# A change to a kernel

A Trainium2 kernel in Tile. Each change is traced through the code before it is run; then its result is given, and at the end why.

## The inputs

From the reference program:

~~~python
D_MODEL = 1024
BATCH = 1
SEQ = 1024
DEPTH = 2
N_A_LAYERS = DEPTH // 2
N_B_LAYERS = DEPTH - N_A_LAYERS
HG_HEADS = 8
HG_DIM = D_MODEL // HG_HEADS
HG_CHUNK = 32
SW_Q_HEADS = 16
SW_KV_HEADS = 4
SW_HEAD_DIM = D_MODEL // SW_Q_HEADS
SW_GROUP = SW_Q_HEADS // SW_KV_HEADS
SW_WINDOW = 128
REL_BUCKETS = 32
REL_MAX_DIST = 128
FFN_DIM = 2816
CONV_WIDTH = 3
ALPHA = (2.0 * DEPTH) ** 0.25
BETA = (8.0 * DEPTH) ** -0.25
LN_EPS = 1e-5
RMS_EPS = 1e-6
kernel_name = "yoco_hgrn2_swa_sink_convffn"
_drawn_inputs = setup_inputs
def setup_inputs(seed: int = 0) -> dict:
    key = jax.random.key(seed)
    ks = jax.random.split(key, 24)
    D, F = D_MODEL, FFN_DIM
    kv_dim = SW_KV_HEADS * SW_HEAD_DIM
    nrm = jax.random.normal
    x = nrm(ks[0], (BATCH, SEQ, D), jnp.float32)
    hgrn_w_in = nrm(ks[1], (N_A_LAYERS, D, 4 * D), jnp.float32) * D ** -0.5
    hgrn_w_in = hgrn_w_in.at[..., 2 * D:3 * D].multiply(BETA)
    hgrn_lb_logits = nrm(ks[2], (N_A_LAYERS + 1, D), jnp.float32) * 0.5
    hgrn_gnorm_w = 1.0 + 0.02 * nrm(ks[3], (N_A_LAYERS, HG_DIM), jnp.float32)
    hgrn_w_out = nrm(ks[4], (N_A_LAYERS, D, D), jnp.float32) * D ** -0.5 * BETA
    swa_w_q = nrm(ks[5], (N_B_LAYERS, D, D), jnp.float32) * D ** -0.5
    swa_sinks = nrm(ks[6], (N_B_LAYERS, SW_Q_HEADS), jnp.float32) * 0.5
    swa_w_out = nrm(ks[7], (N_B_LAYERS, D, D), jnp.float32) * D ** -0.5 * BETA
    shared_w_kv = nrm(ks[8], (D, 2 * kv_dim), jnp.float32) * D ** -0.5
    shared_w_kv = shared_w_kv.at[:, kv_dim:].multiply(BETA)
    rel_bias = nrm(ks[9], (REL_BUCKETS, SW_Q_HEADS), jnp.float32) * 0.5
    ffn_w_in = nrm(ks[10], (DEPTH, D, 2 * F), jnp.float32) * D ** -0.5 * BETA
    ffn_conv_w = nrm(ks[11], (DEPTH, CONV_WIDTH, 2 * F), jnp.float32) * CONV_WIDTH ** -0.5
    ffn_conv_b = nrm(ks[12], (DEPTH, 2 * F), jnp.float32) * 0.02
    ffn_w_out = nrm(ks[13], (DEPTH, F, D), jnp.float32) * F ** -0.5 * BETA
    ln_mix_g = 1.0 + 0.02 * nrm(ks[14], (DEPTH, D), jnp.float32)
    ln_mix_b = 0.02 * nrm(ks[15], (DEPTH, D), jnp.float32)
    ln_ffn_g = 1.0 + 0.02 * nrm(ks[16], (DEPTH, D), jnp.float32)
    ln_ffn_b = 0.02 * nrm(ks[17], (DEPTH, D), jnp.float32)
    return {"x": x, "hgrn_w_in": hgrn_w_in, "hgrn_lb_logits": hgrn_lb_logits,
            "hgrn_gnorm_w": hgrn_gnorm_w, "hgrn_w_out": hgrn_w_out,
            "swa_w_q": swa_w_q, "swa_sinks": swa_sinks, "swa_w_out": swa_w_out,
            "shared_w_kv": shared_w_kv, "rel_bias": rel_bias,
            "ffn_w_in": ffn_w_in, "ffn_conv_w": ffn_conv_w, "ffn_conv_b": ffn_conv_b,
            "ffn_w_out": ffn_w_out, "ln_mix_g": ln_mix_g, "ln_mix_b": ln_mix_b,
            "ln_ffn_g": ln_ffn_g, "ln_ffn_b": ln_ffn_b}
def setup_inputs(seed=0):
    import zlib
    import numpy as np
    out = dict(_drawn_inputs(seed))
    spreads = {}
    factors = {'hgrn_lb_logits': 4.483,
     'hgrn_gnorm_w': 25.717,
     'swa_sinks': 37.944,
     'rel_bias': 4.733,
     'ffn_conv_b': 8.0}
    for name, (base, spread) in spreads.items():
        noise = np.random.default_rng([zlib.crc32(name.encode()), seed]).standard_normal(out[name].shape)
        drawn = base * np.exp(spread * noise) if base else spread * noise
        out[name] = __import__('jax').numpy.asarray(drawn.astype(out[name].dtype))
    for name, factor in factors.items():
        out[name] = (out[name] * factor).astype(out[name].dtype)
    return out
~~~

## The kernel

This version passes the check below. Parts that the changes do not touch are left out, as marked.

~~~python
from contextlib import ExitStack, nullcontext
import numpy as np
import concourse.bass as bass
import concourse.tile as tile
from concourse import mybir
from concourse._compat import with_exitstack
from concourse.masks import make_identity
F32 = mybir.dt.float32
F32R = mybir.dt.float32r
U8 = mybir.dt.uint8
AF = mybir.ActivationFunctionType
ALU = mybir.AluOpType
P = 128
S = 1024
D = 1024
NB = S // P
KC = D // P
NH = 8
FF = 2816
NF = FF // P
ALPHA = float(4.0 ** 0.25)
LN_EPS = 1e-5
RMS_EPS = 1e-6
NEG = -3.0e38
BUCKETS = (list(range(16)) + [16] * 3 + [17] * 2 + [18] * 3 + [19] * 3 + [20] * 4 + [21] * 4
# ... lines 26 to 46 left out
class Order:
    def __init__(self):
        self.t = 0.0
        self.chains = []
    def spawn(self, gen, delay=0.0):
        task = [self.t + delay, gen]
        self.chains.append(task)
        return task
    def step(self, task):
        try:
            wait = next(task[1])
            task[0] = self.t + wait
        except StopIteration:
            task[1] = None
            self.chains.remove(task)
    def tick(self):
        for task in sorted(self.chains, key=lambda k: k[0]):
            if task[0] <= self.t:
                self.step(task)
    def finish(self, tasks):
        for task in tasks:
            while task[1] is not None:
                self.step(task)
@with_exitstack
def trunk(ctx: ExitStack, tc: tile.TileContext, a: dict, out: bass.AP):
    nc = tc.nc
    PS = bass.MemoryType.PSUM
    od = Order()
    EN = mybir.EngineType
    cp = ctx.enter_context(tc.tile_pool(name="cp", bufs=1))
    sm = ctx.enter_context(tc.tile_pool(name="sm", bufs=2))
    mmp = ctx.enter_context(tc.tile_pool(name="mmp", bufs=4, space=PS))
    axp = ctx.enter_context(tc.tile_pool(name="axp", bufs=2, space=PS))
    drp = ctx.enter_context(tc.tile_pool(name="drp", bufs=1, space=bass.MemoryType.DRAM))
    T = cp.tile([P, 2, KC, S], F32R, name="T")
    Y = cp.tile([P, 8, D], F32, name="Y")
    HL = cp.tile([P, 12, 1024], F32R, name="HL")
    ident = cp.tile([P, P], F32, name="ident")
    nhalf = cp.tile([P, 1], F32, name="nhalf")
    par = cp.tile([P, 81], F32, name="par")
    cwt = cp.tile([P, 2, 4, 2 * NF], F32, name="cwt")
    lbt = cp.tile([P, 2, NH], F32, name="lbt")
    msk = cp.tile([P, 8, P], U8, name="msk")
    ones = cp.tile([P, P], F32R, name="ones")
    h2d = drp.tile([P, 8, D], F32, name="h2d")
    ynd = drp.tile([P, 8, D], F32, name="ynd")
    gd = drp.tile([P, NF, S], F32, name="gd")
    rbd = drp.tile([16, P, 2 * P], F32, name="rbd")
    bsd = [drp.tile([P, FF // 256, 2, D], F32, name=f"bsd{l}") for l in range(2)]
    def psmm():
        return mmp.tile([P, 512], F32, name="psmm")
    def psax():
        return axp.tile([P, 1024], F32, name="psax")
    def urgent():
        return tc.high_priority(offset=300)
    ring = {"hl": 4, "raw": 0}
    tail, place = {}, {}
    def raw_tail(pool):
        tail["raw"] = [pool.tile([P, 1024], F32, name=f"raw{i}") for i in range(3)]
    def hl_at(i):
        return HL[:, 2 * i:2 * i + 2, :]
    def load(loads):
        raw = tail["raw"][ring["raw"] % 3]
        ring["raw"] += 1
        for view, src in loads(raw):
            nc.sync.dma_start(view, src)
        return raw
    def low_part(lo, src, hi, eng):
        make = lambda e: e.tensor_tensor(lo, src, hi.bitcast(F32), op=ALU.subtract)
        if isinstance(eng, list):
            eng.append(lambda: make(nc.vector))
        else:
            return make(eng or nc.vector)
    def split_into(hl, raw, eng=None):
        nc.scalar.copy(hl[:, 0], raw)
        low_part(hl[:, 1], raw, hl[:, 0], eng)
        return hl
    def split_raw(raw, eng=None):
        ring["hl"] += 1
        return split_into(hl_at((ring["hl"] - 1) % 6), raw, eng)
    def unit(loads, eng=None):
        return split_raw(load(loads), eng)
    def col_unit(w, c0, eng=None):
        wv = w.rearrange("(kc p) c -> p kc c", p=P)
        hl = unit(lambda r: [(r.rearrange("p (k c) -> p k c", k=KC), wv[:, :, c0:c0 + P])], eng)
        return hl.rearrange("p h (k c) -> p h k c", k=KC)
    def mm3(ps, st, mv, start, stop, n=512):
        nc.tensor.matmul(ps, st(0), mv(0), start=start, stop=False)
        nc.tensor.matmul(ps, st(0), mv(1), start=False, stop=False)
        nc.tensor.matmul(ps, st(1), mv(0), start=False, stop=stop)
        od.t += 3 * n / 2365.0
    def mm32(ps, lhsT, rhs, start=True, stop=True, cost=0.218, **kw):
        nc.tensor.matmul(ps, lhsT, rhs, start=start, stop=stop, **kw)
        od.t += cost
    def tr(ps, src):
        nc.tensor.transpose(ps, src, ident)
        od.t += 0.109
    def proj_T(hl, half, ps):
        for kc in range(KC):
            mm3(ps, lambda i: hl[:, i, kc, :], lambda i: T[:, i, kc, half * 512:(half + 1) * 512],
                kc == 0, kc == KC - 1)
            od.tick()
    def proj_tok(us, tp, ps):
        for i in range(2):
            for kc in range(KC):
                mm3(ps[:, i * 256:(i + 1) * 256], lambda j: T[:, j, kc, (2 * tp + i) * P:(2 * tp + i + 1) * P],
                    lambda j: us[kc // 4][:, j, kc % 4, :], kc == 0, kc == KC - 1, n=256)
                od.tick()
    def split(hi, lo, src, eng=None):
        nc.scalar.copy(hi, src)
        return low_part(lo, src, hi, eng)
    def split_scaled(hi, lo, src, scale):
        nc.scalar.activation(hi, src, AF.Copy, scale=scale)
        nc.vector.scalar_tensor_tensor(lo, src, scale, hi.bitcast(F32), op0=ALU.mult, op1=ALU.subtract)
    half_stats = {}
    def ln_half(tb, i):
        if tb not in half_stats:
            half_stats[tb] = sm.tile([P, 2, 6], F32, name="st", bufs=8)
        nc.vector.bn_stats(half_stats[tb][:, i, :], Y[:, tb, i * 512:(i + 1) * 512])
    def ln_stats(tb):
        st = half_stats.pop(tb)
        mv = sm.tile([P, 2], F32, name="mv")
        rs = sm.tile([P, 1], F32, name="rs")
        nc.vector.bn_aggr(mv, st)
        nc.vector.tensor_scalar(rs, mv[:, 1:2], 1.0, LN_EPS, op0=ALU.mult, op1=ALU.add)
        nc.gpsimd.tensor_tensor(rs, rs, nhalf, op=ALU.pow)
        return mv, rs
    def ln_normal(tb, on_scalar=False):
        y = Y[:, tb, :]
        mv, rs = ln_stats(tb)
        if on_scalar:
            ms = sm.tile([P, 1], F32, name="ms")
            nc.gpsimd.tensor_scalar(ms, mv[:, 0:1], -1.0, None, op0=ALU.mult)
            nc.gpsimd.tensor_tensor(ms, ms, rs, op=ALU.mult)
            nc.scalar.activation(y, y, AF.Identity, bias=ms, scale=rs)
            return
        for q in range(2):
            yq = y[:, q * 512:(q + 1) * 512]
            nc.vector.tensor_scalar(yq, yq, mv[:, 0:1], rs, op0=ALU.subtract, op1=ALU.mult)
    def ln_turn(tb, hf, gcol, bcol, banks, on_vector=0, halves=range(2)):
        for q in halves:
            ps = banks(q)
# ... lines 189 to 198 left out
    def ln_mid(tb, gcol, bcol):
        ln_normal(tb)
        yield 11.0 if tb < 4 else 9.0
        hf = place["hf"](tb)
        for q in range(2):
            ln_turn(tb, hf, gcol, bcol, lambda _: psax()[:, :512], 2, (q,))
            if q == 0:
                yield 1.2
        ts = slice(tb * P, (tb + 1) * P)
        split(T[:, 0, :, ts], T[:, 1, :, ts], hf)
    def ln_rows(tbs, rows, wait, spill):
        for tb in tbs:
            for h in range(2):
                y = Y[:, tb, h * 512:(h + 1) * 512]
                nc.vector.tensor_tensor(y, y, rows[0][h], op=ALU.mult)
                nc.gpsimd.tensor_tensor(y, y, rows[1][h], op=ALU.add)
            nc.sync.dma_start(spill[:, tb, :], Y[:, tb, :])
            yield wait
    def ln_last(tb, rows):
        y = Y[:, tb, :]
        mv, rs = ln_stats(tb)
        n = 1 if tb < NB - 1 else 2
        parts = [slice(h * D // n, (h + 1) * D // n) for h in range(n)]
        for hs in parts:
            nc.vector.scalar_tensor_tensor(y[:, hs], y[:, hs], mv[:, 0:1], rows[0][:, hs],
                                           op0=ALU.subtract, op1=ALU.mult)
        for hs in parts:
            nc.vector.scalar_tensor_tensor(y[:, hs], y[:, hs], rs, rows[1][:, hs], op0=ALU.mult, op1=ALU.add)
            nc.sync.dma_start(out[0, tb * P:(tb + 1) * P, hs], y[:, hs])
    def row_tiles(tiles, g, b):
        for r, v in zip(tiles, (g, b)):
            nc.sync.dma_start(r, bass.AP(tensor=v.tensor, offset=v.offset, ap=[[0, P], [1, D]]))
        return tiles
    def Y_to_T(h0, h1, t0, t1, eng=None):
        ts = slice(t0 * P, t1 * P)
        split(T[:, 0, h0:h1, ts], T[:, 1, h0:h1, ts], Y[:, h0:h1, ts], eng)
    def out_loads(rows, dh, kcs):
        return lambda r: [(r.rearrange("p (k c) -> p k c", c=512)[p0:p0 + n, i, :], src[:, dh * 512:(dh + 1) * 512])
                          for i, kc in enumerate(kcs) for p0, n, src in rows(kc)]
    def out_unit(rows, u, eng=None):
        hl = unit(out_loads(rows, 0, (2 * u, 2 * u + 1)), eng)
        return [hl[:, :, :512], hl[:, :, 512:]]
    def out_late(us, rows, u, TX):
        raw = load(out_loads(rows, 1, (2 * u, 2 * u + 1)))
        place = TX[:, u // 2].rearrange("p h k n -> p (h k n)")[:, u % 2 * 2048:(u % 2 + 1) * 2048]
        pair = place.rearrange("p (b h n) -> p h b n", b=2, h=2)
        split(pair[:, 0], pair[:, 1], raw.rearrange("p (b n) -> p b n", b=2))
        for b in range(2):
            us.append(place[:, b * 1024:(b + 1) * 1024].rearrange("p (h n) -> p h n", h=2))
    def out_part(ps, us, tb, kcs, first=0, last=KC - 1):
        for kc in kcs:
            mm3(ps, lambda j: T[:, j, kc, tb * P:(tb + 1) * P], lambda j: us[kc][:, j, :], kc == first, kc == last)
            od.tick()
# ... lines 252 to 255 left out
        for tb, ps in enumerate(begun):
# ... lines 257 to 280 left out
    sub, add = ALU.subtract, ALU.add
    tt = nc.vector.tensor_tensor
    def piece(j):
        t = HL[:, j, :] if j < 12 else tail["R"][:, j - 12, :]
        return t.rearrange("p (h n) -> p h n", h=2)
    class Up:
        def __init__(self, l, pool, rx):
            self.l, self.rx = l, rx
            self.wv = a["ffn_w_in"][l].rearrange("(kc p) c -> p kc c", p=P)
            self.TX = pool.tile([P, 3, 2, 4, 512], F32R, name="TX")
            self.W, self.raw, self.pieces = {}, {}, 0
        def ln(self, tb, gcol, bcol):
# ... lines 293 to 316 left out
            split(self.TX[:, :2, 0, :, ts], self.TX[:, :2, 1, :, ts], pair)
        def weights(self, fc):
            self.weight_load(fc)
            self.weight_sums(fc)
# ... lines 321 to 337 left out
        def weight_sums(self, fc):
            blocks, r1, r2 = self.raw.pop(fc)
            b11, b21, b12, b22 = r1[:, 0], r1[:, 1], r2[:, 0], r2[:, 1]
            ws = self.W[fc]
            split(ws[6][:, :512], ws[6][:, 512:], b22)
            tt(b11, b12, b11, op=sub)
            tt(b12, b22, b12, op=sub)
            tt(b22, b22, b11, op=sub)
            tt(b21, b21, b22, op=sub)
            split(blocks(1, 0), blocks(1, 1), r1)
            split(blocks(2, 0), blocks(2, 1), r2)
        def product(self, p, fc, ps):
            TX = self.TX
# ... lines 351 to 427 left out
    class Down:
        H = NF // 2
        ORDER = [1, 2, 5, 6, 7, 3, 4]
        def __init__(self, l, raw):
            self.last = l == 1
            self.w, self.sums, self.tasks, self.ahead = a["ffn_w_out"][l], bsd[l], [], []
            self.raw = list(raw)
        def begin(self, pool, banks):
            self.banks = banks
            self.R = pool.tile([P, 2, self.H, 512], F32, name="R")
            n = len(self.ahead) % 3
            self.raw = self.raw[:3 - n] + [pool.tile([P, 1024], F32, name="rd")] + self.raw[3 - n:]
        def block_a(self, dst, k, ar, ac):
            nc.sync.dma_start(dst, gd[:, ac * self.H + k, ar * 512:(ar + 1) * 512])
        def block_b(self, dst, k, br, bc):
            f0 = (br * self.H + k) * P
            nc.sync.dma_start(dst, self.w[f0:f0 + P, bc * 512:(bc + 1) * 512])
        def sum_b(self, dst, k, t):
            i, j = {1: (0, 0), 3: (0, 1), 4: (1, 0), 2: (1, 1)}[t]
            nc.sync.dma_start(dst, self.sums[:, k, i, j * 512:(j + 1) * 512])
        def operands(self, i, k):
            p = self.ORDER[i]
            R = self.R[:, :, k, :] if i > 1 else None
# ... lines 451 to 480 left out
            slots = {3: [10, 11, 12, 13, 14, 2, 7, 8, 9, 0, 1], 4: [6, 3, 4, 5, 2, 0, 1, 6, 3, 4, 5]}
            j = slots[p][k] if p in slots and not self.last else (i * self.H + k) % 15
            j = (j + 4) % 7 if j < 7 else j
            if j < 6:
# ... lines 485 to 492 left out
        def evacuate(self, p, tb, ps, ln):
            lo, hi = [Y[:, t, :].rearrange("p (h n) -> p h n", h=2) for t in (tb, tb + 4)]
            both = ps.unsqueeze(1).to_broadcast([P, 2, 512])
            if p == 1:
                for y in (lo, hi):
                    nc.vector.scalar_tensor_tensor(y, y, ALPHA, both, op0=ALU.mult, op1=ALU.add)
            elif p in (6, 7):
                tt(hi, hi, both, op=add)
            for y in {2: [lo[:, 0]], 5: [lo[:, 1], hi[:, 1]], 6: [lo[:, 1]], 3: [lo[:, 1]], 4: [hi[:, 0]]}.get(p, []):
                tt(y, y, ps, op=add)
            if p in (2, 3, 4, 7):
                ln_half(tb if p in (2, 3) else tb + 4, 0 if p in (2, 4) else 1)
            if p in (3, 4):
                task = ln(tb if p == 3 else tb + 4, self)
                if task is not None:
                    self.tasks.append(od.spawn(task))
        def product(self, i, ln):
            p, H = self.ORDER[i], self.H
            banks = self.banks[i % 2]
            hls, late = dict(enumerate(self.ahead)) if i == 0 else {}, H - (4 if p == 4 or self.last and p == 3 else 5)
            if self.last and p == 4:
                late = 0
            held = []
            steps = [(k, tb) for k in range(late) for tb in range(4)]
            for k, tb in steps + [(k, tb) for tb in range(4) for k in range(late, H)]:
                if k not in hls:
                    hls[k] = self.operands(i, k)
                hl = hls[k]
# ... lines 521 to 523 left out
                if k == H - 1:
                    if i < 2:
                        self.later.append(lambda p=p, tb=tb: self.evacuate(p, tb, banks[tb], ln))
                    elif self.last and p == 3:
                        held.append(tb)
                        if tb > 1:
                            self.evacuate(p, held.pop(0), banks[tb - 2], ln)
# ... lines 531 to 535 left out
        def run(self, mid_rows, end_rows, ln):
            self.later = []
            rows = row_tiles([self.free_rows(3 + j) for j in range(2)], *mid_rows)
            def shift(tb, r, op):
                if r is rows[0]:
                    nc.sync.dma_start(Y[:, tb, :], ynd[:, tb, :])
                tt(Y[:, tb, :], Y[:, tb, :], r, op=op)
            for tb in (0, 4, 1, 5, 2, 6, 3, 7):
                for r, op in zip(rows, (ALU.mult, add)):
                    self.later.append(lambda tb=tb, r=r, op=op: shift(tb, r, op))
            for i in range(7):
                for n, _ in enumerate(self.product(i, ln)):
                    if n % 4 == 3 and 44 * i + n > 8 and self.later:
                        self.later.pop(0)()
                    if i == 5 and n == 20 and end_rows is not None:
                        row_tiles([self.free_rows(j) for j in range(2)], *end_rows)
            return self.tasks
        def free_rows(self, j):
            return self.R[:, 0, 2 * j:2 * j + 2, :].rearrange("p a n -> p (a n)")
    x = a["x"][0]
    w_in = a["hgrn_w_in"][0]
    w_iv = w_in.rearrange("(kc p) c -> p kc c", p=P)
    hgrn_pool = tc.tile_pool(name="hp", bufs=1, reuse_waits="tile")
    with tc.tile_pool(name="t", bufs=1, reuse_waits="tile") as raws, hgrn_pool as hp:
        raw_tail(raws)
        def ig_load(h, u):
            return load(lambda r: [(r.rearrange("p (k g c) -> p k g c", k=4, g=2)[:, :, g, :],
                                    w_iv[:, 4 * u:4 * u + 4, (2 + g) * D + h * P:(2 + g) * D + (h + 1) * P])
                                   for g in range(2)])
        def ig_split(raw, eng=None):
            return split_raw(raw, eng).rearrange("p h (k c) -> p h k c", k=4)
        VG = {}
        def ig_block(h, us, tp):
            if tp == 0:
                VG[h] = (hp.tile([P, NB, P], F32, name="V"), hp.tile([P, NB, P], F32, name="G"))
            V, G = VG[h]
            ps = psmm()
            proj_tok(us, tp, ps)
            pv = ps.rearrange("p (t g c) -> p t g c", t=2, g=2)
            ts = slice(2 * tp, 2 * tp + 2)
            nc.scalar.copy(V[:, ts, :], pv[:, :, 0, :])
            nc.scalar.activation(G[:, ts, :], pv[:, :, 1, :], AF.Sigmoid)
            return nc.vector.tensor_tensor(G[:, ts, :], G[:, ts, :], pv[:, :, 1, :], op=ALU.mult)
        nc.gpsimd.memset(nhalf, -0.5)
        make_identity(nc, ident)
        one = hp.tile([P, P], F32, name="one")
        nc.gpsimd.memset(one, 1.0)
        nc.gpsimd.tensor_copy(ones, one)
        A = hp.tile([P, NB, P], F32, name="A")
        nc.gpsimd.memset(A, 0.0)
        with tc.tile_pool(name="ep", bufs=1, reuse_waits="tile") as ep:
            pr = ep.tile([81, P], F32, name="pr")
            def x_load(tb):
                nc.sync.dma_start(Y[:, tb, :], x[tb * P:(tb + 1) * P, :])
            def x_block(tb):
                ps = psax()
                for kc in range(KC):
                    tr(ps[:, kc * P:(kc + 1) * P], Y[:, tb, kc * P:(kc + 1) * P])
                ts = slice(tb * P, (tb + 1) * P)
                split(T[:, 0, :, ts], T[:, 1, :, ts], ps.rearrange("p (k t) -> p k t", k=KC))
            def x_pair(tb):
                yield 0.0
                x_block(tb)
                yield 0.5
                x_block(tb + 1)
            warm = sm.tile([P, 1], F32, name="warm")
            nc.scalar.copy(warm, nhalf)
            with tc.manual_schedule(engines={EN.PE, EN.SP, EN.Activation, EN.DVE}):
                x_load(0)
                raw0 = ig_load(0, 0)
                x_load(1)
                raw1 = ig_load(0, 1)
                for tb in range(2, 4):
                    x_load(tb)
                us = [ig_split(raw0, nc.gpsimd)]
                x_block(0)
                x_block(1)
                us.append(ig_split(raw1))
                ahead = od.spawn(x_pair(2), 2.0)
                ig_block(0, us, 0)
                od.finish([ahead])
                for i, n in enumerate(("hgrn_lb_logits", "ln_mix_g", "ln_mix_b", "ln_ffn_g", "ln_ffn_b")):
                    nc.sync.dma_start(pr[16 * i:16 * (i + 1), :], a[n].rearrange("r (k p) -> (r k) p", p=P))
                nc.sync.dma_start(pr[80:81, :], a["hgrn_gnorm_w"])
                for tb in range(4, NB):
                    x_load(tb)
            for tp in range(1, NB // 2 - 1):
                ahead = od.spawn(x_pair(2 * tp + 2), 2.0)
                ig_block(0, us, tp)
                od.finish([ahead])
            mf = hp.tile([P, 8, P], F32, name="kd")
            nc.sync.dma_start(mf, a["masks"])
            nc.vector.tensor_copy(msk, mf)
            ps = psmm()
            nc.tensor.transpose(ps[:, :81], pr, ident[:81, :81])
            nc.vector.tensor_copy(par, ps[:, :81])
            lm = ep.tile([P, NH], F32, name="lm")
            le = ep.tile([P, 2, NH], F32, name="le")
# ... lines 634 to 636 left out
            nc.scalar.activation(le, le, AF.Exp)
            nc.vector.tensor_tensor(lm, le[:, 0, :], le[:, 1, :], op=ALU.add)
            nc.vector.reciprocal(lm, lm)
            nc.vector.tensor_tensor(lbt[:, 0, :], le[:, 0, :], lm, op=ALU.mult)
            nc.vector.tensor_scalar(lbt[:, 1, :], lbt[:, 0, :], -1.0, 1.0, op0=ALU.mult, op1=ALU.add)
            ig_block(0, us, NB // 2 - 1)
        def conv_params():
            yield 30.0
            for l in range(2):
                for k in range(2):
                    cr = hp.tile([88, P], F32, name="cr", bufs=2)
                    for j in range(2):
                        q = 2 * k + j
                        src = a["ffn_conv_w"][l, q] if q < 3 else a["ffn_conv_b"][l]
                        nc.scalar.dma_start(cr[44 * j:44 * (j + 1), :], src.rearrange("(c p) -> c p", p=P))
                    ps = psmm()
                    nc.tensor.transpose(ps[:, :88], cr, ident[:88, :88])
                    nc.vector.tensor_copy(cwt[:, l, 2 * k:2 * k + 2, :],
                                          ps[:, :88].rearrange("p (a b) -> p a b", a=2))
                    yield 0.0
            rb = hp.tile([32, 16], F32, name="rb")
            nc.scalar.dma_start(rb, a["rel_bias"])
            oh = hp.tile([32, 2 * P], F32, name="oh")
            nc.scalar.dma_start(oh, a["onehot"])
            yield 0.0
            ps = psmm()
            nc.tensor.matmul(ps[:16, :2 * P], rb, oh, start=True, stop=True)
            rl = hp.tile([16, 2 * P], F32, name="rl")
            nc.vector.tensor_copy(rl, ps[:16, :2 * P])
            nc.scalar.dma_start(rbd, rl.unsqueeze(1).to_broadcast([16, P, 2 * P]))
        params = od.spawn(conv_params())
        def qf_units(h):
            return [col_unit(w_in, g * D + h * P) for g in range(2)]
        def qf(h, hq, hf):
            qs = hp.tile([P, S], F32, name="qs")
            fg = hp.tile([P, S], F32, name="fg")
            kp = hp.tile([P, S], F32, name="kp")
            for half in range(2):
                ts = slice(half * 512, (half + 1) * 512)
                ps = psmm()
                proj_T(hf, half, ps)
                nc.scalar.activation(fg[:, ts], ps, AF.Sigmoid)
                nc.vector.tensor_scalar(fg[:, ts], fg[:, ts], lbt[:, 1, h:h + 1], lbt[:, 0, h:h + 1],
                                        op0=ALU.mult, op1=ALU.add)
                nc.vector.tensor_scalar(kp[:, ts], fg[:, ts], -1.0, 1.0, op0=ALU.mult, op1=ALU.add)
                ps = psmm()
                proj_T(hq, half, ps)
                nc.scalar.activation(qs[:, ts], ps, AF.Sigmoid)
                last = nc.vector.tensor_tensor(qs[:, ts], qs[:, ts], ps, op=ALU.mult)
            return qs, fg, kp, last
        def recur(h, qs, fg, kp):
            qp = hp.tile([P, S], F32, name="qp")
            tot = hp.tile([P, S], F32, name="tot")
            def products(raw, name):
                hl = hp.tile([P, 2, raw.shape[1]], F32R, name=name)
                split(hl[:, 0, :], hl[:, 1, :], raw)
                return hl
            def column_sums(hl):
                ps = psax()
                n = hl.shape[2] // 512
                for j in range(n):
                    for k in range(2):
                        mm32(ps[:, j * 512:(j + 1) * 512], ones, hl[:, k, j * 512:(j + 1) * 512], k == 0, k == 1, 0.217)
                return ps
            def place(dst, mask, src):
                nc.vector.copy_predicated(dst, mask.unsqueeze(1).to_broadcast(list(dst.shape)), src)
            def scores(mi):
                ps = psax()
                for c in range(NB):
                    cs = slice(c * P, (c + 1) * P)
                    mm32(ps[:, cs], kp[:, cs], qp[:, cs])
                return lambda: place(A, msk[:, mi, :], ps.rearrange("p (c t) -> p c t", c=NB))
            level = [fg, 0]
            def update(i):
                m = 1 << i
                nb = S // (2 * m)
                Tm, off = level
                qv = qp.rearrange("p (b u m) -> p b u m", u=2, m=m)
                kv = kp.rearrange("p (b u m) -> p b u m", u=2, m=m)
                tv = Tm[:, off:off + 2 * nb].rearrange("p (b u) -> p b u", u=2)
                nc.vector.tensor_tensor(qv[:, :, 1, :], qv[:, :, 1, :],
                                        tv[:, :, 0:1].to_broadcast([P, nb, m]), op=ALU.mult)
                nc.gpsimd.tensor_tensor(kv[:, :, 0, :], kv[:, :, 0, :],
                                        tv[:, :, 1:2].to_broadcast([P, nb, m]), op=ALU.mult)
                noff = 0 if i == 0 else off + 2 * nb
                nc.vector.tensor_tensor(tot[:, noff:noff + nb], tv[:, :, 0], tv[:, :, 1], op=ALU.mult)
                level[:] = tot, noff
            yield 0.0
            r0 = hp.tile([P, S], F32, name="St")
            nc.gpsimd.tensor_tensor(r0, qs, kp, op=ALU.mult)
            p0 = products(r0, "p0")
            nc.vector.tensor_tensor(qp, qs, fg, op=ALU.mult)
            r1 = hp.tile([P, S // 2], F32, name="kd")
            nc.vector.tensor_tensor(r1, kp[:, 0::2], qp[:, 1::2], op=ALU.mult)
            p1 = products(r1, "p1")
            update(0)
            r2 = hp.tile([P, 2, S // 4, 2], F32, name="og")
            for j in range(2):
                nc.vector.tensor_tensor(r2[:, j], kp[:, j::4].unsqueeze(2).to_broadcast([P, S // 4, 2]),
                                        qp.rearrange("p (b u) -> p b u", u=4)[:, :, 2:], op=ALU.mult)
            yield 8.0 if h == NH - 1 else 5.0
            ps = column_sums(p0)
            place(A, msk[:, 0, :], ps.rearrange("p (c t) -> p c t", c=NB))
            ps = column_sums(p1)
            place(A[:, :, 1::2], msk[:, 1, 1::2], ps[:, :512].rearrange("p (c t) -> p c t", c=NB))
            p2 = products(r2.rearrange("p j b u -> p (j b u)"), "p0")
            update(1)
            yield 3.0
            ps = column_sums(p2)
# ... lines 746 to 749 left out
            for i in range(2, 7):
# ... lines 751 to 753 left out
                else:
                    ps = psax()
                    pv = ps.rearrange("p (c t) -> p c t", c=NB)
                    for c in range(NB):
                        for b in range(P // (2 * m)):
                            o = 2 * m * b
                            mm32(ps[o:o + m, c * P + o + m:c * P + o + 2 * m],
                                 kp[:, c * P + o:c * P + o + m],
                                 qp[:, c * P + o + m:c * P + o + 2 * m], cost=0.056 * m / 32,
                                 tile_position=(0, o))
                    def put():
                        for b in range(P // (2 * m)):
                            o = 2 * m * b
                            nc.scalar.copy(A[o:o + m, :, o + m:o + 2 * m], pv[o:o + m, :, o + m:o + 2 * m])
                update(i)
                put()
                yield 2.2
            off = level[1]
            ps = psax()
            for c in range(NB):
                cs = slice(c * P, (c + 1) * P)
                tr(ps[:, cs], kp[:, cs])
            kd = hp.tile([P, S], F32, name="kd")
            nc.scalar.copy(kd, ps)
            yield 2.2
            V, G = VG[h]
# ... lines 780 to 783 left out
            St = hp.tile([P, NB, P], F32, name="St")
            for c in range(NB - 1):
# ... lines 786 to 788 left out
                else:
                    nc.vector.scalar_tensor_tensor(St[:, c + 1, :], St[:, c, :], tot[:, off + c:off + c + 1], pc,
                                                   op0=ALU.mult, op1=ALU.add)
            yield 2.6
            ps = psax()
# ... lines 794 to 798 left out
            og = hp.tile([P, NB, P], F32, name="og")
            ss = sm.tile([P, NB], F32, name="ss")
            pv = ps.rearrange("p (c t) -> p c t", c=NB)
            for c in range(NB):
                nc.scalar.activation(og[:, c, :], pv[:, c, :], AF.Square, accum_out=ss[:, c:c + 1])
            nc.gpsimd.tensor_scalar(ss, ss, 1.0 / P, RMS_EPS, op0=ALU.mult, op1=ALU.add)
            nc.gpsimd.tensor_tensor(ss, ss, nhalf.to_broadcast([P, NB]), op=ALU.pow)
            nc.vector.tensor_tensor(og, pv, G, op=ALU.mult)
            nc.vector.tensor_tensor(og, og, ss.unsqueeze(2).to_broadcast([P, NB, P]), op=ALU.mult)
            values_done[0] = h
            yield 8.0
            ps = psax()
            for c in range(NB):
                tr(ps[:, c * P:(c + 1) * P], og[:, c, :])
            if h < NH - 1:
                nc.scalar.activation(Y[:, h, :], ps, AF.Copy, scale=par[:, 80:81])
            else:
                for t in range(0, NB, 2):
                    ts = slice(t * P, (t + 2) * P)
                    split_scaled(T[:, 0, h, ts], T[:, 1, h, ts], ps[:, ts], par[:, 80:81])
        pairs = FF // 256
        loads_at = {i: i for i in range(20)} | {22: 20, 25: 21}
        stage_no = [-1]
        def sum_rows(i):
            j = 4 + 2 * (i % 2) if i < 20 else 6
            return Y[:, j:j + 2, :]
        def sums_begin():
            stage_no[0] += 1
            i = loads_at.get(stage_no[0] - 2)
            if i is not None:
                nc.sync.dma_start(bsd[i // pairs][:, i % pairs, :, :], sum_rows(i))
            i = loads_at.get(stage_no[0])
            if i is not None:
                for r in range(2):
                    row = (r * pairs + i % pairs) * P
                    nc.sync.dma_start(sum_rows(i)[:, r, :], a["ffn_w_out"][i // pairs][row:row + P, :])
        def sums_end(last):
            i = loads_at.get(stage_no[0] - 1)
            if i is not None:
                blocks = sum_rows(i).rearrange("p a (b n) -> p a b n", b=2)
                (b11, b12), (b21, b22) = [(blocks[:, r, 0], blocks[:, r, 1]) for r in range(2)]
                with tc.issue_after(last.ins):
                    tt(b11, b12, b11, op=sub)
                    tt(b12, b22, b12, op=sub)
                    tt(b22, b22, b11, op=sub)
                    tt(b21, b21, b22, op=sub)
        values_done = [-1]
        lead = [0, 3, 2, 2, 2, 2, 1, 1]
        with tc.manual_schedule(engines={EN.PE, EN.SP}):
            *q, _ = qf(0, *qf_units(0))
            qfs = qf_units(1)
            task = od.spawn(recur(0, *q))
            for h in range(1, NH):
                *nq, last = qf(h, *qfs)
                us = [ig_split(ig_load(h, u)) for u in range(2)]
                if h < NH - 1:
                    qfs = qf_units(h + 1)
                sums_begin()
                sums_end(last)
                for tp in range(NB // 2):
                    if tp == lead[h]:
                        od.finish([task])
                        task = od.spawn(recur(h, *nq))
                    sums_begin()
                    sums_end(ig_block(h, us, tp))
        od.finish([params])
        wo = a["hgrn_w_out"][0]
        rows1 = lambda k: [(0, P, wo[k * P:(k + 1) * P, :])]
        for half in range(2):
            for h in range(0, NH - 1, 2):
                Y_to_T(h, min(h + 2, NH - 1), 4 * half, 4 * half + 4)
        us = []
        for u in range(4):
            us += out_unit(rows1, u)
        begun = []
        for tb in range(4):
            begun.append(psmm())
            out_part(begun[tb], us, tb, range(KC - 1))
        while values_done[0] < NH - 1:
            od.step(task)
        ps = psax()
        for tb in range(4, 6):
            begun.append(ps[:, (tb - 4) * 512:(tb - 3) * 512])
            out_part(begun[tb], us, tb, range(KC - 1))
        od.finish([task])
    def ffn(l, begun, us, rows, resid, gcol, bcol, end_rows, ln):
        with tc.tile_pool(name=f"t{l}", bufs=1, reuse_waits="tile") as pool:
            tail["R"] = pool.tile([P, 3, 1024], F32R, name="HT")
            tail["raw"] = [pool.tile([P, 1024], F32, name=f"rx{i}") for i in range(3)]
            down = Down(l, tail["raw"])
            with tc.tile_pool(name=f"u{l}", bufs=1, reuse_waits="tile") as pu:
                up = Up(l, pu, tail["raw"])
                lns = out_proj(us, begun, rows, resid, up, lambda tb: up.ln(tb, gcol, bcol))
                up.run(lns, down)
            with tc.tile_pool(name=f"d{l}", bufs=1, reuse_waits="tile") as pd:
                down.begin(pd, up.pairs)
                place["hf"] = lambda tb: down.free_rows(2 + tb % 2).rearrange("p (k t) -> p k t", k=KC)
                return down.run((a["ln_mix_g"][l], a["ln_mix_b"][l]), end_rows, ln)
    def ln_next(tb, down):
        return ln_mid(tb, 48, 64)
    lns = ffn(0, begun, us, rows1, lambda tb: x[tb * P:(tb + 1) * P, :], 16, 32, None, ln_next)
    with (tc.tile_pool(name="ta", bufs=1, reuse_waits="tile") as raws,
          tc.tile_pool(name="at", bufs=1, reuse_waits="tile") as at):
        raw_tail(raws)
        Kh = at.tile([P, 2, 2, S], F32R, name="Kh")
        tri = at.tile([P, 2, P], F32, name="tri")
        nc.scalar.dma_start(tri, a["tri"])
        sk = at.tile([P, 16], F32, name="sk")
        nc.scalar.dma_start(sk, bass.AP(tensor=a["swa_sinks"].tensor, offset=0, ap=[[0, P], [1, 16]]))
        place["hf"] = lambda tb: at.tile([P, KC, P], F32, name="q", bufs=3)
        rows = []
        for v in (a["ln_ffn_g"][0], a["ln_ffn_b"][0]):
            rows.append([at.tile([P, 512], F32, name="X", bufs=4) for _ in range(2)])
            for h in range(2):
                nc.sync.dma_start(rows[-1][h], bass.AP(tensor=v.tensor, offset=v.offset + h * 512,
                                                       ap=[[0, P], [1, 512]]))
        wkv = a["shared_w_kv"]
        wkvv = wkv.rearrange("(kc p) c -> p kc c", p=P)
        Kl = at.tile([P, 2, S], F32R, name="Kl")
        Vt = at.tile([P, NB, 256], F32, name="Vt")
        khl, uv = [], []
        for c in range(2):
            hl = split_into(hl_at(4 + c), load(lambda r: [(r.rearrange("p (k c) -> p k c", k=KC),
                                                       wkvv[:, :, c * P:(c + 1) * P])]))
            khl.append(hl.rearrange("p h (k c) -> p h k c", k=KC))
        for u in range(2):
            hl = split_into(hl_at(u), load(lambda r: [(r.rearrange("p (k c) -> p k c", k=4),
                                                           wkvv[:, 4 * u:4 * u + 4, 256:512])]))
            uv.append(hl.rearrange("p h (k c) -> p h k c", k=4))
        def k_part(half):
            ts = slice(half * 512, (half + 1) * 512)
            for c in range(2):
                ps = psmm()
                proj_T(khl[c], half, ps)
                for e in range(2):
                    es, os = slice(64 * e, 64 * e + 64), slice(64 - 64 * e, 128 - 64 * e)
                    hi = Kh[es, c, e, ts]
                    nc.scalar.copy(hi, ps[es])
                    nc.vector.tensor_tensor(Kl[es, c, ts], ps[es], hi.bitcast(F32), op=ALU.subtract)
                    nc.scalar.copy(Kh[os, c, e, ts], ps[es])
        nsk = at.tile([P, 16], F32, name="nsk")
        nc.gpsimd.tensor_scalar(nsk, sk, -1.0, None, op0=ALU.mult)
        def v_part(tp):
            ps = psmm()
            proj_tok(uv, tp, ps)
            nc.scalar.copy(Vt[:, 2 * tp:2 * tp + 2, :], ps.rearrange("p (a b) -> p a b", a=2))
        wq = a["swa_w_q"][0].rearrange("(kc p) (h e) -> p kc h e", p=P, e=64)
        W0 = at.tile([P, 2, 4, P], F32, name="W0")
        bfs = {}
        def bias_load(c):
            pp, r = divmod(c, 4)
            bfs[c] = at.tile([P, 2, P], F32, name="bf", bufs=3)
            nc.sync.dma_start(bfs[c], bass.AP(tensor=rbd.tensor, offset=rbd.offset + (8 * pp + r) * 2 * P * P + P - 1,
                                              ap=[[2 * P - 1, P], [8 * P * P, 2], [1, P]]))
        lows = []
        def q_unit(c):
            bias_load(c)
            pp, r = divmod(c, 4)
            ring["hl"] = (2, 3, 4, 5, 0, 1, 4, 5)[c]
            hl = unit(lambda t: [(t.rearrange("p (k g e) -> p k g e", k=KC, g=2)[:, :, g, :],
                                  wq[:, :, 8 * pp + 4 * g + r, :]) for g in range(2)], lows)
            return hl.rearrange("p h (k c) -> p h k c", k=KC)
        def q_proj(hl):
            qs, done = [], []
            yield qs, done
            for half in range(2):
                q = at.tile([P, 2, 512], F32R, name="q", bufs=3)
# ... lines 966 to 975 left out
        def q_split(q, ps):
            for e in range(2):
                es, os = slice(64 * e, 64 * e + 64), slice(64 - 64 * e, 128 - 64 * e)
                nc.scalar.activation(q[es, e, :], ps[es], AF.Copy, scale=0.125)
                nc.vector.scalar_tensor_tensor(q[os, e, :], ps[es], 0.125, q[es, e, :].bitcast(F32),
                                               op0=ALU.mult, op1=ALU.subtract)
        def attend(c, bp, q):
# ... lines 983 to 994 left out
            X = at.tile([P, 2, 2, P], F32, name="X", bufs=4)
# ... lines 996 to 1007 left out
            nm = sm.tile([P, 2, 2], F32, name="nm")
            se = sm.tile([P, 2, 2], F32, name="se")
            dn = sm.tile([P, 2, 2], F32, name="dn")
# ... lines 1011 to 1029 left out
            W = W0 if bp % 2 else Y[:, NB - 1, :].rearrange("p (k g s) -> p k g s", k=2, g=4)
# ... lines 1031 to 1050 left out
        def rows2(k):
            pp, r = divmod(k, 4)
            return [(64 * e, 64, wo2[(8 * pp + 4 * e + r) * 64:(8 * pp + 4 * e + r + 1) * 64, :]) for e in range(2)]
# ... lines 1054 to 1073 left out
        def make_lows():
            while lows:
                lows.pop(0)()
        flight = []
        with tc.manual_schedule(engines={EN.PE, EN.Activation, EN.DVE, EN.Pool}):
# ... lines 1079 to 1098 left out
            nc.scalar.activation(sm.tile([P, 1], F32, name="warm"), nhalf, AF.Exp)
# ... lines 1100 to 1155 left out
    def ln_end(tb, down):
        ln_last(tb, [down.free_rows(j) for j in range(2)])
    ffn(1, begun, us, rows2, lambda tb: h2d[:, tb, :], 24, 40, (a["ln_ffn_g"][1], a["ln_ffn_b"][1]), ln_end)
_INS = ["x", "hgrn_w_in", "hgrn_lb_logits", "hgrn_gnorm_w", "hgrn_w_out", "swa_w_q", "swa_sinks", "swa_w_out",
        "shared_w_kv", "rel_bias", "ffn_w_in", "ffn_conv_w", "ffn_conv_b", "ffn_w_out",
        "ln_mix_g", "ln_mix_b", "ln_ffn_g", "ln_ffn_b"]
def build(arrays):
    import concourse.bacc as bacc
    nc = bacc.Bacc("TRN2", target_bir_lowering=False, num_devices=1, dynamic_dma_scratch_size=1024)
    aps = {n: nc.dram_tensor(f"in_{n}_dram", v.shape, mybir.dt.from_np(v.dtype), kind="ExternalInput").ap()
           for n, v in arrays.items()}
    out = nc.dram_tensor("out_0_dram", (1, S, D), F32, kind="ExternalOutput").ap()
    with tile.TileContext(nc) as tc, tc.manual_schedule(engines={mybir.EngineType.PE}):
        trunk(tc, aps, out)
    return nc
def kernel(**inputs):
    from concourse.bass_utils import run_bass_kernel_spmd
    arrays = {n: np.ascontiguousarray(inputs[n]) for n in _INS}
    arrays.update(constant_arrays())
    nc = build(arrays)
    r = run_bass_kernel_spmd(nc, [{f"in_{n}_dram": v for n, v in arrays.items()}], core_ids=[0])
    return r.results[0]["out_0_dram"]
~~~

## The check

Each version is built for the chip and then run in the instruction-level simulator with its race detector on. The run must end, and the outputs must be finite and agree with the reference within bounds. A version can fail by a data race, a semaphore race, a deadlock, NaN or inf, wrong values, a read of memory that it has not written, or a refusal by the build. The simulator fills memory that was never written with NaN and refuses most reads of bytes that still belong to an earlier tile. Tile gives a tile its slot at its first write; tiles of one tag take their slots in the order in which the code first writes them, while other ready work may be reordered; a deadlock over slots is found when the kernel is built. The race detector takes semaphore waits and drains, with what follows from them, as order. Queue order serves between TensorE's matmuls and transposes, except in the row-tile case below; on another engine it does not order a compute instruction's write after an earlier compute instruction's read, whatever the distance. It also counts as data races, when nothing orders them, two engines on one PSUM bank and 32-partition quadrant, reads included; two matmuls from different row tiles of one tiling mode into one bank and quadrant; and two Pool instructions in which different Q7 cores both read or both write the same 16 partitions, the cores being counted from each operand's start partition. A wait on an engine's compute instruction covers its earlier compute instructions. Most reads of SBUF or PSUM bytes last written under another tensor's name are refused, padding included.

## Change 1, to the kernel above

~~~diff
--- before.py
+++ after.py
@@ -574,8 +574,8 @@
             pv = ps.rearrange("p (t g c) -> p t g c", t=2, g=2)
             ts = slice(2 * tp, 2 * tp + 2)
             nc.scalar.copy(V[:, ts, :], pv[:, :, 0, :])
-            nc.scalar.activation(G[:, ts, :], pv[:, :, 1, :], AF.Sigmoid)
-            return nc.vector.tensor_tensor(G[:, ts, :], G[:, ts, :], pv[:, :, 1, :], op=ALU.mult)
+            act = nc.scalar.activation(G[:, ts, :], pv[:, :, 1, :], AF.Sigmoid)
+            return act, nc.vector.tensor_tensor(G[:, ts, :], G[:, ts, :], pv[:, :, 1, :], op=ALU.mult)
         nc.gpsimd.memset(nhalf, -0.5)
         make_identity(nc, ident)
         one = hp.tile([P, P], F32, name="one")
@@ -665,25 +665,28 @@
             nc.vector.tensor_copy(rl, ps[:16, :2 * P])
             nc.scalar.dma_start(rbd, rl.unsqueeze(1).to_broadcast([16, P, 2 * P]))
         params = od.spawn(conv_params())
-        def qf_units(h):
-            return [col_unit(w_in, g * D + h * P) for g in range(2)]
-        def qf(h, hq, hf):
+        def qf_load(h, g):
+            wv = w_in.rearrange("(kc p) c -> p kc c", p=P)
+            c0 = g * D + h * P
+            return load(lambda r: [(r.rearrange("p (k c) -> p k c", k=KC), wv[:, :, c0:c0 + P])])
+        def qf_split(raw):
+            return split_raw(raw).rearrange("p h (k c) -> p h k c", k=KC)
+        def qf(h, weights):
             qs = hp.tile([P, S], F32, name="qs")
             fg = hp.tile([P, S], F32, name="fg")
             kp = hp.tile([P, S], F32, name="kp")
             for half in range(2):
                 ts = slice(half * 512, (half + 1) * 512)
                 ps = psmm()
-                proj_T(hf, half, ps)
+                proj_T(weights["f"], half, ps)
                 nc.scalar.activation(fg[:, ts], ps, AF.Sigmoid)
-                nc.vector.tensor_scalar(fg[:, ts], fg[:, ts], lbt[:, 1, h:h + 1], lbt[:, 0, h:h + 1],
-                                        op0=ALU.mult, op1=ALU.add)
-                nc.vector.tensor_scalar(kp[:, ts], fg[:, ts], -1.0, 1.0, op0=ALU.mult, op1=ALU.add)
+                nc.scalar.activation(fg[:, ts], fg[:, ts], AF.Identity, bias=lbt[:, 0, h:h + 1], scale=lbt[:, 1, h:h + 1])
+                yield nc.scalar.activation(kp[:, ts], fg[:, ts], AF.Identity, bias=one[:, 0:1], scale=-1.0), None
                 ps = psmm()
-                proj_T(hq, half, ps)
-                nc.scalar.activation(qs[:, ts], ps, AF.Sigmoid)
-                last = nc.vector.tensor_tensor(qs[:, ts], qs[:, ts], ps, op=ALU.mult)
-            return qs, fg, kp, last
+                proj_T(weights["q"], half, ps)
+                act = nc.scalar.activation(qs[:, ts], ps, AF.Sigmoid)
+                yield act, nc.vector.tensor_tensor(qs[:, ts], qs[:, ts], ps, op=ALU.mult)
+            weights["out"] = qs, fg, kp
         def recur(h, qs, fg, kp):
             qp = hp.tile([P, S], F32, name="qp")
             tot = hp.tile([P, S], F32, name="tot")
@@ -723,7 +726,7 @@
                 level[:] = tot, noff
             yield 0.0
             r0 = hp.tile([P, S], F32, name="St")
-            nc.gpsimd.tensor_tensor(r0, qs, kp, op=ALU.mult)
+            nc.vector.tensor_tensor(r0, qs, kp, op=ALU.mult)
             p0 = products(r0, "p0")
             nc.vector.tensor_tensor(qp, qs, fg, op=ALU.mult)
             r1 = hp.tile([P, S // 2], F32, name="kd")
@@ -817,50 +820,69 @@
                     ts = slice(t * P, (t + 2) * P)
                     split_scaled(T[:, 0, h, ts], T[:, 1, h, ts], ps[:, ts], par[:, 80:81])
         pairs = FF // 256
-        loads_at = {i: i for i in range(20)} | {22: 20, 25: 21}
-        stage_no = [-1]
-        def sum_rows(i):
-            j = 4 + 2 * (i % 2) if i < 20 else 6
-            return Y[:, j:j + 2, :]
-        def sums_begin():
-            stage_no[0] += 1
-            i = loads_at.get(stage_no[0] - 2)
-            if i is not None:
-                nc.sync.dma_start(bsd[i // pairs][:, i % pairs, :, :], sum_rows(i))
-            i = loads_at.get(stage_no[0])
-            if i is not None:
+        loads_at = {}
+        for r, slots in ((2, range(0, 17, 4)), (4, range(1, 30, 4)), (6, range(2, 35, 4))):
+            for n in slots:
+                loads_at[n] = r
+        units = {n: i for i, n in enumerate(sorted(loads_at))}
+        slot_no = [-1]
+        anchor = {}
+        def slot_begin():
+            slot_no[0] += 1
+            n = slot_no[0] - 3
+            if n in units:
+                i = units[n]
+                nc.sync.dma_start(bsd[i // pairs][:, i % pairs, :, :], Y[:, loads_at[n]:loads_at[n] + 2, :])
+            n = slot_no[0]
+            if n in units:
+                i = units[n]
                 for r in range(2):
                     row = (r * pairs + i % pairs) * P
-                    nc.sync.dma_start(sum_rows(i)[:, r, :], a["ffn_w_out"][i // pairs][row:row + P, :])
-        def sums_end(last):
-            i = loads_at.get(stage_no[0] - 1)
-            if i is not None:
-                blocks = sum_rows(i).rearrange("p a (b n) -> p a b n", b=2)
-                (b11, b12), (b21, b22) = [(blocks[:, r, 0], blocks[:, r, 1]) for r in range(2)]
-                with tc.issue_after(last.ins):
-                    tt(b11, b12, b11, op=sub)
-                    tt(b12, b22, b12, op=sub)
-                    tt(b22, b22, b11, op=sub)
-                    tt(b21, b21, b22, op=sub)
+                    nc.sync.dma_start(Y[:, loads_at[n] + r, :], a["ffn_w_out"][i // pairs][row:row + P, :])
+        def slot_end(act, dve, *makes):
+            anchor["act"], anchor["dve"] = act, dve or anchor["dve"]
+            with tc.issue_after(anchor["act"].ins), tc.issue_after(anchor["dve"].ins):
+                for make in makes:
+                    make()
+                n = slot_no[0] - 2
+                if n in units:
+                    blocks = Y[:, loads_at[n]:loads_at[n] + 2, :].rearrange("p a (b n) -> p a b n", b=2)
+                    (b11, b12), (b21, b22) = [(blocks[:, r, 0], blocks[:, r, 1]) for r in range(2)]
+                    with tc.high_priority(offset=-200):
+                        tt(b11, b12, b11, op=sub)
+                        tt(b12, b22, b12, op=sub)
+                        tt(b22, b22, b11, op=sub)
+                        tt(b21, b21, b22, op=sub)
         values_done = [-1]
         lead = [0, 3, 2, 2, 2, 2, 1, 1]
         with tc.manual_schedule(engines={EN.PE, EN.SP}):
-            *q, _ = qf(0, *qf_units(0))
-            qfs = qf_units(1)
-            task = od.spawn(recur(0, *q))
+            w = {g: qf_split(qf_load(0, k)) for k, g in enumerate("qf")}
+            for _, anchor["dve"] in qf(0, w):
+                pass
+            task = od.spawn(recur(0, *w["out"]))
+            w = {g: qf_split(qf_load(1, k)) for k, g in enumerate("qf")}
             for h in range(1, NH):
-                *nq, last = qf(h, *qfs)
-                us = [ig_split(ig_load(h, u)) for u in range(2)]
+                us, nw = [], {}
+                raws = [ig_load(h, u) for u in range(2)]
+                make_ig = [lambda u=u: us.append(ig_split(raws[u])) for u in range(2)]
+                steps = qf(h, w)
+                for make in ((), make_ig[:1], make_ig[1:], ()):
+                    slot_begin()
+                    slot_end(*next(steps), *make)
+                for _ in steps:
+                    pass
                 if h < NH - 1:
-                    qfs = qf_units(h + 1)
-                sums_begin()
-                sums_end(last)
+                    nraw = {g: qf_load(h + 1, k) for k, g in ((1, "f"), (0, "q"))}
+                    make_w = [lambda g=g: nw.update({g: qf_split(nraw[g])}) for g in "fq"]
+                else:
+                    make_w = []
                 for tp in range(NB // 2):
                     if tp == lead[h]:
                         od.finish([task])
-                        task = od.spawn(recur(h, *nq))
-                    sums_begin()
-                    sums_end(ig_block(h, us, tp))
+                        task = od.spawn(recur(h, *w["out"]))
+                    slot_begin()
+                    slot_end(*ig_block(h, us, tp), *(make_w[tp - 1:tp] if tp else ()))
+                w = nw
         od.finish([params])
         wo = a["hgrn_w_out"][0]
         rows1 = lambda k: [(0, P, wo[k * P:(k + 1) * P, :])]
~~~

### Trace

**Step 1. The hunks.**
- `ig_block` returns the ACT sigmoid and the DVE product as a pair.
- `qf_units`/`qf` become `qf_load`, `qf_split` and a generator `qf(h, weights)` with four yields. The affine steps on `fg` and `kp` move from DVE to ACT, with `lbt` and `one[:, 0:1]` as operands. Tags `qs`, `fg`, `kp` keep one slot each.
- `r0` in `recur` moves from Pool to DVE.
- The `bsd` sums use Y rows 2 to 7 in slots, with a load at n, sums at the end of n+2 and a store at n+3.
- `slot_end` wraps the weight splits and the sums in two `issue_after` blocks. The driver loop has 8 slots per head.

**Step 2. Are the new ACT operands legal and written?** `activation(fg, fg, AF.Identity, bias=lbt[:, 0, h:h + 1], scale=lbt[:, 1, h:h + 1])` gives lb + (1-lb)·sigmoid, as before. `one` was filled by `nc.gpsimd.memset(one, 1.0)` in `hp` and never shares its tag. The Trainium skill's ScalarE page gives func(scale·in + bias) with per-partition pointers allowed. Values are kept. `r0` reads `qs` and `kp` in SBUF, legal on DVE.

**Step 3. Python mechanics.** After four `next(steps)`, `for _ in steps: pass` resumes the generator and sets `weights["out"]` before any `recur(h, *w["out"])`. `anchor["dve"]` is set by the last yield of `qf(0, w)`. `make_w[tp - 1:tp]` gives f at tp 1, q at tp 2, nothing at tp 3. Rebinding `raws` does not disturb the pool already entered. These close.

**Step 4. Raw and HL rings.** Before head 0, `raw` is 2 and `hl` is 6. Head 0 takes HL 0,1; head 1 weights take 2,3 with raw 1,2. Head 1 `ig_load` takes raw 0,1 and the splits take HL 4,5. Head 2 weights take raw 2,0 and HL 0,1. Head 2 ig takes raw 1,2 and HL 2,3. Each reuse comes after the last traced reader. Closed.

**Step 5. Y rows.** Slots: 5 + 8 + 9 = 22 = 2·11 units. Head h covers slots 8(h-1) to 8(h-1)+7. Rows 2,3: last load 16, sums 18, store 19. `recur(2)` is spawned before slot 14 and writes `Y[:, 2, :]` after waits of at least 5 + 3 + 11 + 2.2 + 2.6 + 8 = 31.8 us of projection. Slots 14 to 18 are 5 · 5.2 = 26 us, so the store is traced first. Rows 4,5: store 32, `recur(4)` spawned before slot 30. Rows 6,7: store 37, `recur(6)` spawned before slot 45. A reload at n+4 follows the store at n+3. Closed.

**Step 6. What do the splits now wait for?** In head 1:
- slot 0 yields the `kp` activation of half 0, with no make;
- slot 1 yields the `qs` sigmoid of half 0, then `make_ig[0]`;
- slot 2 yields the `kp` activation of half 1, then `make_ig[1]`.

So the ACT copy of `us[1]` is held behind `yield nc.scalar.activation(kp[:, ts], ...)` by `tc.issue_after(anchor["act"].ins)`. Before the change `kp` was written by DVE, and `ig_split` had no edge to it.

**Step 7. When can that activation issue?** `kp` is `hp.tile([P, S], F32, name="kp")` with `bufs=1`. Head 1's tile needs head 0's slot, which frees only after every accessor in `recur(0)`. The last printed one is `tr(ps[:, cs], kp[:, cs])` on PE, after the five passes of `for i in range(2, 7)`. The question is where these transposes stand in the PE order, which `manual_schedule` fixes as traced.

**Step 8. Running `Order` for `recur(0)`.** It is spawned just before head 1's `qf`. Each `proj_T` tick follows 3·512/2365 = 0.6495 us, and `qf(1)` has 32 ticks. The task's own cost is added to `od.t` before its next wait is set, so waits count projection time only.
- Tick 1: reaches `yield 0.0`.
- Tick 2: products, `yield 5.0`; 8 ticks.
- Tick 10: column sums, `yield 3.0`; 5 ticks.
- Tick 15: `column_sums(p2)`, then i = 2 at the earliest, `yield 2.2`; 4 ticks.
- Ticks 19, 23, 27, 31: i = 3, 4, 5, 6.

After tick 31, 2.2 us is required. Tick 32 gives 0.65. Then `ig_block(1, us, 0)` ticks every 0.325 us: four give 1.95 in total, five give 2.27. The transposes of head 0's `kp` are therefore traced at the fifth tick, after kc = 4. Lines 746 to 753 of `recur` are left out; a further yield there could only delay them.

**Step 9. Which weights has kc = 4 used?** `proj_tok` reads `us[kc // 4]`, so kc = 4 reads `us[1]`. That matmul precedes the transposes on PE. The chain is:
- PE matmul kc = 4 of tp 0 needs the split of `us[1]`;
- its ACT copy must issue after head 1's `kp` activation, half 1;
- that activation needs the `kp` slot, hence the transposes in `recur(0)`;
- the transposes stand behind the kc = 4 matmul on PE.

This is a closed cycle.

**Step 10. Does anything break the cycle?** Half 1 writes the same `kp` tile as half 0, so neither gets a slot earlier. `tc.high_priority(offset=-200)` covers only the sums. The `od.finish([task])` of head 1 comes at tp 3, too late. The NoSync edge allows issue without completion, but issue is what the missing slot blocks. For later heads, such as `recur(1)` spawned at tp 3, an extra 5.2 us block plus 20.8 us of `qf` passes first, which may suffice; head 1 does not have it.

**Step 11. PSUM.** The four `psmm` banks of `qf(1)` are evacuated by the `fg` and `qs` sigmoids and the DVE product on `qs`, and the old `fg` and `qs` tiles are last read early in `recur(0)`. No separate cycle arises there, and Tile orders ACT and DVE on each bank.

**Step 12. Weighing.** Values, rings and Y rows hold. The cycle through the one-slot `kp`, the new ACT anchor and the fixed PE order follows from printed lines and does not depend on engine timing. The forecast is a slot deadlock found when the kernel is built, at head 1's first `ig_block`. The main uncertainty is how the builder treats the ordering edge.

Verdict before the run: it deadlocks (chance of passing: 14 in 100).

### Result

The version deadlocked.

~~~text
DeadlockException: Deadlock detected!
Tile kp_587 (needed by I-634, InstActivation from kernel.py::684) is waiting for a slot of tag 'kp' (without tag= or offset=, a tile's tag is its name) of pool 'hp' (bufs=1); all of that tag's slots are held by kp_462.
Tile tot_1117 (needed by I-1134, InstTensorTensor from kernel.py::725) is waiting for a slot of tag 'tot' (without tag= or offset=, a tile's tag is its name) of pool 'hp' (bufs=1); all of that tag's slots are held by tot_593.
Tile qp_1116 (needed by I-1126, InstTensorTensor from kernel.py::731) is waiting for a slot of tag 'qp' (without tag= or offset=, a tile's tag is its name) of pool 'hp' (bufs=1); all of that tag's slots are held by qp_592.
If the tiles on a line above must be live at the same time, raise bufs= for their tag or give some of them another tag.
  line 1197, in kernel: nc = build(arrays)
  line 1190, in build: with tile.TileContext(nc) as tc, tc.manual_schedule(engines={mybir.EngineType.PE}):
~~~

## Trying a fix

Steps 6 to 9 found this cycle: I-634 is head 1's first `kp` activation, kp_587 its tile, and kp_462 head 0's. The `tot_1117` and `qp_1116` lines are recur(1) stuck behind it. The anchor must need no `kp` slot; the preceding `fg` affine serves, without another 4 KiB slot.

~~~diff
--- before.py
+++ after.py
@@ -681,6 +681,7 @@
                 proj_T(weights["f"], half, ps)
                 nc.scalar.activation(fg[:, ts], ps, AF.Sigmoid)
-                nc.scalar.activation(fg[:, ts], fg[:, ts], AF.Identity, bias=lbt[:, 0, h:h + 1], scale=lbt[:, 1, h:h + 1])
-                yield nc.scalar.activation(kp[:, ts], fg[:, ts], AF.Identity, bias=one[:, 0:1], scale=-1.0), None
+                act = nc.scalar.activation(fg[:, ts], fg[:, ts], AF.Identity, bias=lbt[:, 0, h:h + 1], scale=lbt[:, 1, h:h + 1])
+                nc.scalar.activation(kp[:, ts], fg[:, ts], AF.Identity, bias=one[:, 0:1], scale=-1.0)
+                yield act, None
                 ps = psmm()
                 proj_T(weights["q"], half, ps)
~~~

The old `fg` is last read by `update(0)`, traced at tick 2 of `recur(0)`, so the split of `us[1]` no longer waits for the `kp` transposes. The other anchors need `qs`, freed equally early, or `G`, whose last reader is traced before the next `qf` uses the anchored weights. No space is added. The risk is a data race or second slot cycle around the left-out lines of `recur`; a pass is more likely. Chance of passing: 80 in 100.

The patched version passed the check.

The pass confirms that moving the anchor to the `fg` affine removes the cycle and that no second slot cycle or race hid behind it; the patched version was not run on a chip. It cures the fault, since no split is anchored to a write that needs the `kp` slot; the `kp` activation stays on ACT and all splits stay anchored. It gives up only the order of a split behind `kp`. Untested: both `make_ig` entries in slot 1, behind the `qs` sigmoid.

## Why change 1 failed

The rule combines two things that the code prints, one slot for `kp` and a PE order fixed as traced, with the effect of an `issue_after` edge: issue order on one engine. Work on the PE path must not be queued behind a write whose slot is freed by later PE work. In the kernel before the change the `kp` write was on DVE, and no split was anchored to it.

On a chip. The build stops while the instructions are being ordered, so no program exists and nothing reaches a chip.

The trace in hindsight. The forecast of a deadlock was right, by the true cause. Steps 6 to 9 decided it and hold. Recounted: 3·512/2365 = 0.6495 us per `proj_T` tick; ticks 2, 10, 15, 19, 23, 27, 31; then 0.65 + 4·0.325 = 1.95 is below 2.2, and a fifth tick gives 2.27, so the matmul of kc = 4 comes first. The 5 + 8 + 9 = 22 units and 31.8 us against 26 us also hold. Step 8 allowed for yields in left-out lines, which could only delay the transposes. The failure settles the doubt in step 12: the edge, though without a semaphore, closed the cycle. The "which may suffice" of step 10 for later heads stays open, because the patched version no longer has that anchor.

To carry over. When `issue_after` anchors work to an instruction that writes a tile still waiting for its slot, find every access to the earlier tile that holds the slot, and check that none of them needs the anchored work, be it directly or through an instruction that must go before it on the fixed PE queue.
